# Start-up of the input stage: modulation slab loads, their buffers, the first two tile turns and the split of the input weights

A Trainium2 kernel in raw Bass, reviewed for correctness before it was run.

## The reference

~~~python
import math
import jax, jax.numpy as jnp
from jax import lax
import numpy as np
D_MODEL = 1024
BATCH = 1
SEQ = 512
DEPTH = 1
DEC_BATCH = 1
DEC_SEQ = 1024
PAST_LEN = 128
N_HEADS_ATTN = 8
QK_NOPE_DIM = 64
QK_ROPE_DIM = 32
V_HEAD_DIM = 64
Q_LORA_RANK = 256
KV_LORA_RANK = 128
ROPE_THETA = 10000.0
Q_BLOCK = 128
D_ATTN = N_HEADS_ATTN * V_HEAD_DIM
N_HEADS_SSD = 8
SSD_HEAD_DIM = 64
D_SSD = N_HEADS_SSD * SSD_HEAD_DIM
SSD_GROUPS = 2
D_STATE = 64
D_CONV = 5
CHUNK = 128
CONV_DIM = D_SSD + 2 * SSD_GROUPS * D_STATE
D_MIX = D_ATTN + D_SSD
D_IN_PROJ = Q_LORA_RANK + KV_LORA_RANK + QK_ROPE_DIM + D_SSD + CONV_DIM + 2 * N_HEADS_SSD
N_EXPERTS = 16
CAPACITY_FACTOR = 2
D_EXPERT = 2048
N_MOD = 6
EPS = 1e-6
kernel_name = 'hymba_mla_ssd_ec_moe_encoder'
def _rms(x):
    xf = x.astype(jnp.float32)
    return xf * lax.rsqrt(jnp.mean(xf * xf, axis=-1, keepdims=True) + EPS)
def _rmsnorm(x, w):
    return (_rms(x) * w.astype(jnp.float32)).astype(x.dtype)
def _rope_tables(seq, dtype):
    pos = jnp.arange(seq, dtype=jnp.float32)
    inv = 1.0 / (ROPE_THETA ** (jnp.arange(0, QK_ROPE_DIM, 2, dtype=jnp.float32) / QK_ROPE_DIM))
    ang = pos[:, None] * inv[None, :]
    return jnp.cos(ang).astype(dtype), jnp.sin(ang).astype(dtype)
def _rope(x, cos, sin):
    x1, x2 = jnp.split(x, 2, axis=-1)
    return jnp.concatenate([x1 * cos - x2 * sin, x2 * cos + x1 * sin], axis=-1)
def _mla(cq, ckv, kr, q_norm_w, w_uq, kv_norm_w, w_ukv, attn_norm_w):
    b, s, _ = cq.shape
    cos, sin = _rope_tables(s, cq.dtype)
    q = (_rmsnorm(cq, q_norm_w) @ w_uq).reshape(b, s, N_HEADS_ATTN, QK_NOPE_DIM + QK_ROPE_DIM)
    q_nope, q_rope = jnp.split(q, [QK_NOPE_DIM], axis=-1)
    q_rope = _rope(q_rope, cos[:, None, :], sin[:, None, :])
    kv = (_rmsnorm(ckv, kv_norm_w) @ w_ukv).reshape(b, s, N_HEADS_ATTN, QK_NOPE_DIM + V_HEAD_DIM)
    k_nope, v = jnp.split(kv, [QK_NOPE_DIM], axis=-1)
    k_rope = _rope(kr, cos, sin)
    scale = (QK_NOPE_DIM + QK_ROPE_DIM) ** -0.5
    nb = s // Q_BLOCK
    def to_blocks(t):
        return jnp.moveaxis(t.reshape(b, nb, Q_BLOCK, N_HEADS_ATTN, t.shape[-1]), 1, 0)
    def attend(blk):
        qn, qr = blk
        sc = jnp.einsum('bqhd,bkhd->bhqk', qn, k_nope) + jnp.einsum('bqhr,bkr->bhqk', qr, k_rope)
        p = jax.nn.softmax(sc.astype(jnp.float32) * scale, axis=-1).astype(v.dtype)
        return jnp.einsum('bhqk,bkhd->bqhd', p, v)
    o = lax.map(attend, (to_blocks(q_nope), to_blocks(q_rope)))
    o = jnp.moveaxis(o, 0, 1).reshape(b, s, D_ATTN)
    return _rmsnorm(o, attn_norm_w)
def _dwconv(u, w, bias):
    out = lax.conv_general_dilated(u, w[:, None, :], window_strides=(1,),
                                   padding=[(D_CONV // 2, D_CONV // 2)],
                                   dimension_numbers=('NWC', 'WIO', 'NWC'),
                                   feature_group_count=u.shape[-1])
    return out + bias
def _ssd_scan(x, dt, a, bm, cm):
    b, l, nh, p = x.shape
    g, n = bm.shape[2], bm.shape[3]
    r = nh // g
    nc = l // CHUNK
    x = x.astype(jnp.float32).reshape(b, nc, CHUNK, g, r, p)
    dt = dt.reshape(b, nc, CHUNK, g, r)
    bm = bm.astype(jnp.float32).reshape(b, nc, CHUNK, g, n)
    cm = cm.astype(jnp.float32).reshape(b, nc, CHUNK, g, n)
    cs = jnp.cumsum(dt * a.reshape(g, r), axis=2)
    lower = jnp.tril(jnp.ones((CHUNK, CHUNK), bool))[None, None, :, :, None, None]
    seg = cs[:, :, :, None] - cs[:, :, None, :]
    decay_in = jnp.exp(jnp.where(lower, seg, -jnp.inf))
    cb = jnp.einsum('bcqgn,bcsgn->bcqsg', cm, bm)
    m = cb[..., None] * decay_in * dt[:, :, None]
    y_diag = jnp.einsum('bcqsgr,bcsgrp->bcqgrp', m, x)
    decay_out = jnp.exp(cs[:, :, -1:] - cs)
    states = jnp.einsum('bcsgn,bcsgr,bcsgrp->bcgrpn', bm, decay_out * dt, x)
    chunk_decay = jnp.exp(cs[:, :, -1])
    def step(carry, inp):
        st, dec = inp
        return carry * dec[..., None, None] + st, carry
    init = jnp.zeros((b, g, r, p, n), jnp.float32)
    _, s_in = lax.scan(step, init, (jnp.moveaxis(states, 1, 0), jnp.moveaxis(chunk_decay, 1, 0)))
    s_in = jnp.moveaxis(s_in, 0, 1)
    y_off = jnp.einsum('bcqgn,bcgrpn->bcqgrp', cm, s_in) * jnp.exp(cs)[..., None]
    return (y_diag + y_off).reshape(b, l, nh, p)
def _ssd_mixer(z, xbc, dt_raw, conv_w, conv_b, a_log, dt_bias, d_skip, ssd_norm_w):
    b, s, _ = z.shape
    f32 = jnp.float32
    xbc = jax.nn.silu(_dwconv(xbc, conv_w, conv_b))
    xs, bm, cm = jnp.split(xbc, [D_SSD, D_SSD + SSD_GROUPS * D_STATE], axis=-1)
    xh = xs.reshape(b, s, N_HEADS_SSD, SSD_HEAD_DIM)
    bm = bm.reshape(b, s, SSD_GROUPS, D_STATE)
    cm = cm.reshape(b, s, SSD_GROUPS, D_STATE)
    dt = jax.nn.softplus(dt_raw.astype(f32).reshape(b, s, 2, N_HEADS_SSD) + dt_bias.astype(f32))
    a = -jnp.exp(a_log.astype(f32))
    flip = lambda t: jnp.flip(t, axis=1)
    y_fwd = _ssd_scan(xh, dt[:, :, 0], a[0], bm, cm)
    y_bwd = flip(_ssd_scan(flip(xh), flip(dt[:, :, 1]), a[1], flip(bm), flip(cm)))
    y = y_fwd + y_bwd + d_skip.astype(f32)[:, None] * xh.astype(f32)
    y = y.reshape(b, s, D_SSD) * jax.nn.silu(z.astype(f32))
    y = _rms(y.reshape(b, s, SSD_GROUPS, D_SSD // SSD_GROUPS)).reshape(b, s, D_SSD)
    return (y * ssd_norm_w.astype(f32)).astype(z.dtype)
def _ec_moe(h, w_router, w_gate, w_up, w_down):
    b, s, d = h.shape
    t = b * s
    tok = h.reshape(t, d)
    aff = jax.nn.softmax((tok @ w_router).astype(jnp.float32), axis=-1)
    cap = max(1, CAPACITY_FACTOR * t // N_EXPERTS)
    gate, idx = lax.top_k(aff.T, cap)
    xe = tok[idx]
    hid = jax.nn.silu(jnp.einsum('ecd,edf->ecf', xe, w_gate)) * jnp.einsum('ecd,edf->ecf', xe, w_up)
    ye = jnp.einsum('ecf,efd->ecd', hid, w_down) * gate[..., None].astype(h.dtype)
    out = jnp.zeros_like(tok).at[idx.reshape(-1)].add(ye.reshape(-1, d))
    return out.reshape(b, s, d)
def _layer(x, c, w_ada, b_ada, norm1_w, w_in, q_norm_w, w_uq, kv_norm_w, w_ukv, attn_norm_w,
           conv_w, conv_b, a_log, dt_bias, d_skip, ssd_norm_w, w_out, norm2_w,
           w_router, w_gate, w_up, w_down):
    mod = jax.nn.silu(c) @ w_ada + b_ada
    sh1, sc1, g1, sh2, sc2, g2 = jnp.split(mod[:, None, :], N_MOD, axis=-1)
    h = _rmsnorm(x, norm1_w) * (1.0 + sc1) + sh1
    proj = h @ w_in
    offs = np.cumsum([Q_LORA_RANK, KV_LORA_RANK, QK_ROPE_DIM, D_SSD, CONV_DIM]).tolist()
    cq, ckv, kr, z, xbc, dt_raw = jnp.split(proj, offs, axis=-1)
    y_attn = _mla(cq, ckv, kr, q_norm_w, w_uq, kv_norm_w, w_ukv, attn_norm_w)
    y_ssd = _ssd_mixer(z, xbc, dt_raw, conv_w, conv_b, a_log, dt_bias, d_skip, ssd_norm_w)
    x = x + g1 * (jnp.concatenate([y_attn, y_ssd], axis=-1) @ w_out)
    h = _rmsnorm(x, norm2_w) * (1.0 + sc2) + sh2
    return x + g2 * _ec_moe(h, w_router, w_gate, w_up, w_down)
def setup_inputs(seed: int = 0) -> dict:
    key = jax.random.key(seed)
    ks = jax.random.split(key, 32)
    f32 = jnp.float32
    nrm = lambda k, shape, sc: jax.random.normal(k, shape, f32) * sc
    gain = lambda k, shape: 1.0 + 0.05 * jax.random.normal(k, shape, f32)
    L = DEPTH
    dt0 = jnp.exp(jax.random.uniform(ks[14], (L, 2, N_HEADS_SSD), f32, math.log(1e-3), math.log(1e-1)))
    return {
        'x_prompt': nrm(ks[0], (BATCH, SEQ, D_MODEL), 1.0),
        'x_sample': nrm(ks[1], (DEC_BATCH, DEC_SEQ, D_MODEL), 1.0),
        'c_prompt': nrm(ks[2], (BATCH, D_MODEL), 1.0),
        'c_sample': nrm(ks[3], (DEC_BATCH, D_MODEL), 1.0),
        'w_ada': nrm(ks[4], (L, D_MODEL, N_MOD * D_MODEL), 0.5 * D_MODEL ** -0.5),
        'b_ada': nrm(ks[5], (L, N_MOD * D_MODEL), 0.01),
        'norm1_w': gain(ks[6], (L, D_MODEL)),
        'w_in': nrm(ks[7], (L, D_MODEL, D_IN_PROJ), D_MODEL ** -0.5),
        'q_norm_w': gain(ks[8], (L, Q_LORA_RANK)),
        'w_uq': nrm(ks[9], (L, Q_LORA_RANK, N_HEADS_ATTN * (QK_NOPE_DIM + QK_ROPE_DIM)), Q_LORA_RANK ** -0.5),
        'kv_norm_w': gain(ks[10], (L, KV_LORA_RANK)),
        'w_ukv': nrm(ks[11], (L, KV_LORA_RANK, N_HEADS_ATTN * (QK_NOPE_DIM + V_HEAD_DIM)), KV_LORA_RANK ** -0.5),
        'attn_norm_w': gain(ks[12], (L, D_ATTN)),
        'conv_w': nrm(ks[13], (L, D_CONV, CONV_DIM), D_CONV ** -0.5),
        'conv_b': nrm(ks[15], (L, CONV_DIM), 0.01),
        'a_log': jnp.log(jax.random.uniform(ks[16], (L, 2, N_HEADS_SSD), f32, 1.0, 16.0)),
        'dt_bias': dt0 + jnp.log(-jnp.expm1(-dt0)),
        'd_skip': gain(ks[17], (L, N_HEADS_SSD)),
        'ssd_norm_w': gain(ks[18], (L, D_SSD)),
        'w_out': nrm(ks[19], (L, D_MIX, D_MODEL), D_MIX ** -0.5),
        'norm2_w': gain(ks[20], (L, D_MODEL)),
        'w_router': nrm(ks[21], (L, D_MODEL, N_EXPERTS), D_MODEL ** -0.5),
        'w_gate': nrm(ks[22], (L, N_EXPERTS, D_MODEL, D_EXPERT), D_MODEL ** -0.5),
        'w_up': nrm(ks[23], (L, N_EXPERTS, D_MODEL, D_EXPERT), D_MODEL ** -0.5),
        'w_down': nrm(ks[24], (L, N_EXPERTS, D_EXPERT, D_MODEL), D_EXPERT ** -0.5),
        'final_norm_w': gain(ks[25], (D_MODEL,)),
    }
def reference(x_prompt, x_sample, c_prompt, c_sample, w_ada, b_ada, norm1_w, w_in,
              q_norm_w, w_uq, kv_norm_w, w_ukv, attn_norm_w, conv_w, conv_b, a_log,
              dt_bias, d_skip, ssd_norm_w, w_out, norm2_w, w_router, w_gate, w_up,
              w_down, final_norm_w):
    layer_params = (w_ada, b_ada, norm1_w, w_in, q_norm_w, w_uq, kv_norm_w, w_ukv, attn_norm_w,
                    conv_w, conv_b, a_log, dt_bias, d_skip, ssd_norm_w, w_out, norm2_w,
                    w_router, w_gate, w_up, w_down)
    def trunk(x, c):
        for i in range(DEPTH):
            x = _layer(x, c, *[prm[i] for prm in layer_params])
        return _rmsnorm(x, final_norm_w)
    y_prompt = trunk(x_prompt, c_prompt)
    y_sample = trunk(x_sample, c_sample)
    return (y_prompt, y_sample)
_drawn_inputs = setup_inputs
def setup_inputs(seed=0):
    import zlib
    import numpy as np
    out = dict(_drawn_inputs(seed))
    spreads = {}
    factors = {'b_ada': 3.719,
     'norm1_w': 3.203,
     'q_norm_w': 8.0,
     'kv_norm_w': 4.241,
     'attn_norm_w': 5.35,
     'conv_b': 8.0,
     'd_skip': 148.817,
     'ssd_norm_w': 4.385,
     'norm2_w': 5.853}
    for name, (base, spread) in spreads.items():
        noise = np.random.default_rng([zlib.crc32(name.encode()), seed]).standard_normal(out[name].shape)
        drawn = base * np.exp(spread * noise) if base else spread * noise
        out[name] = __import__('jax').numpy.asarray(drawn.astype(out[name].dtype))
    for name, factor in factors.items():
        out[name] = (out[name] * factor).astype(out[name].dtype)
    return out
~~~

## The kernel before

This version passed the check below.

Parts that the change does not touch are left out, as marked.

~~~python
from contextlib import ExitStack
import concourse.bass as bass
from concourse import mybir
ALU = mybir.AluOpType
ACT = mybir.ActivationFunctionType
AX_X = mybir.AxisListType.X
F32 = mybir.dt.float32
U32 = mybir.dt.uint32
F32R = mybir.dt.float32r
P = 128
D = 1024
KD = D // P
T_OF = (512, 1024)
NT = sum(T_OF) // P
TILES = ((0, 4), (4, 12))
NH, DN, DR, DV = 8, 64, 32, 64
DQK = DN + DR
QL, KVL = 256, 128
NS, HP, DS = 8, 64, 64
DSSD = NS * HP
CONV = DSSD + 2 * 2 * DS
KC = CONV // P
TAPS = 5
NAT = QL + KVL + DR
Z0, X0, DT0 = NAT, NAT + DSSD, NAT + DSSD + CONV
DIN = DT0 + 2 * NS
NE, FE = 16, 2048
CAP = (64, 128)
EPS = 1e-6
SCALE = float(DQK) ** -0.5
SPANS = ((0, 2, 0), (2, 4, 0), (4, 10, 1), (10, 12, 1))
COLS = {}
# ... lines 33 to 37 left out
NCOL = _at
ROW_DTB, ROW_ALOG, ROW_D, NROW = 0, 16, 32, 40
M_ID, M_LE, M_GT, M_GE, M_LT, M_ONE = range(6)
D_CSF, D_CSB, D_OUTF, D_OUTB, D_TOT = range(5)
R_Z, R_XN, R_CB, R_CT, R_SF, R_SB = 0, 512, 1024, 1280, 1408, 1664
R_DT = 1920
RW = 1984
N_LATER = TILES[1][1] - TILES[1][0]
# ... lines 46 to 83 left out
class Core:
    def __init__(self, nc, ctx, io):
        self.nc, self.ctx, self.io = nc, ctx, io
        self.banks = ctx.enter_context(nc.psum_tensor("banks", [P, 8 * 512], F32))
# ... lines 88 to 106 left out
    def sbuf(self, name, shape, dtype=F32):
        return self.ctx.enter_context(self.nc.sbuf_tensor(name, shape, dtype))
    def small(self, name, shape, dtype=F32):
        return self.stage.enter_context(self.nc.sbuf_tensor(name, shape, dtype))
# ... lines 111 to 114 left out
    def sem(self, name):
        if name not in self.sems:
            self.sems[name] = self.nc.alloc_semaphore(name)
# ... lines 118 to 132 left out
    def dram(self, name, shape):
        return self.nc.dram_tensor(name, shape, F32, kind="Internal").ap()
# ... lines 135 to 151 left out
ARENA = 44032
A_KT, A_WUQ, A_V = 0, 8192, 9728
A_KN, A_JUNKM, A_MIXT = 13824, 15360, 15872
A_QN, A_CN, A_CT2, A_ROT = 17920, 19456, 20224, 20992
A_REC, A_CBDT, A_QT = 21504, 25472, 27520
A_KROT, A_MODT, A_E = 29568, 29824, 29952
A_LATER = 31168
A_SLAB = A_NAT = A_LATER
A_P, A_PT, A_O, A_Y, A_OT = 35264, 37312, 39360, 41408, 43456
SLABS = 4
def mod_rows(nc, bank, silu, slab, k0, k1):
    for k in range(k0, k1):
        for q in range(4):
            mm = nc.tensor.matmul(bank[32 * q:32 * q + 2, 0:P], silu[:, k, :], slab[:, k, P * q:P * q + P],
                                  start=(k == 0), stop=(k == KD - 1))
    return mm
def mod_columns(nc, core, bank, slab):
    b0, _ = COLS["b_ada"]
    bias = core.cols[:, bass.ds(slab * 4 + b0, 4)].unsqueeze(2).broadcast_to([P, 4, 2])
    return nc.vector.tensor_tensor(core.mod[:, bass.ds(slab * 4, 4), :],
                                   bank[:, 0:P].rearrange("p (q c) -> p q c", q=4)[:, :, 0:2], bias, ALU.add)
def modulated_gain(nc, core, order, name, out, at):
    n0, n1 = COLS[name]
    gain = core.cols[:, n0:n1].unsqueeze(2).broadcast_to([P, KD, 2])
    order.link(nc.vector.tensor_scalar(out[:], core.mod[:, at:at + KD, :], 1.0, None, ALU.add))
    order.link(nc.vector.tensor_tensor(out[:], out[:], gain, ALU.mult))
def load_tile(sp, dst, x_of, g, request, sem):
    return sp.dma_start(dst, x_of[request][0][bass.ds((g - TILES[request][0]) * P, P), :]).then_inc(sem, 16)
NPAIR = NT // 2
LATE_ODD = (NT - 3, NT - 1)
L_DT, L_Z, L_X = NAT, NAT + 16, NAT + 16 + DSSD
F_X, F_XB1, F_XC, F_XCT, F_XNAT, F_CB, F_XW, F_BN = 0, 2048, 3608, 5144, 6680, 7192, 7704, 8728
F_SOFT, F_W, F_NAT, F_Z, F_DOUT = 8984, 9176, 9216, 9632, 10144
F_SB, F_BTZ, F_CARRY, F_STEPS, F_DTR, F_APOS = 10240, 12032, 12544, 13056, 13312, 13376
F_KJUNK, F_KT4, F_KSS = F_XC, F_XC + 1024, F_XC + 768
F_SLAB, F_RAW_NZ, F_RAW_X = 2048, (10240, 2048, 3904), (10240, 6144)
FRONT = 13392
E_FULL, E_XB0 = 0, 1024
E_RAW_NZ, E_RAW_DT, E_MODT = 0, 1856, 1984
E_NAT, E_WUKV, E_CQ = 0, 640, 1664
E_SUMS, E_XT = 0, 768
EARLY = 2584
def rope(eng, link, out1, out2, x1, x2, cos, sin, t):
    eng.tensor_tensor(t[0], x1, cos, ALU.mult)
    eng.tensor_tensor(t[1], x2, sin, ALU.mult)
    eng.tensor_tensor(t[2], x2, cos, ALU.mult)
    link(eng.tensor_tensor(t[3], x1, sin, ALU.mult))
    eng.tensor_tensor(out1, t[0], t[1], ALU.subtract)
    return eng.tensor_tensor(out2, t[2], t[3], ALU.add)
class EarlyKeys:
    def __init__(self, core, F):
        A, E, sem = core.lasting, core.early, core.sem
        self.core, self.nc, self.sem = core, core.nc, sem
        self.lat = E.at(E_NAT, TILES[0][1], NAT - QL)
# ... lines 206 to 236 left out
    def load_weight(self, sp):
# ... lines 238 to 240 left out
        for name, n in (("ssd_z_out", 16), ("ssd_x_out", 16), ("ssd_cb_out0", 16), ("ssd_ct_out0", 16), ("ssd_steps_out0", 16),
                        ("ssd_sf_out0", 32), ("ssd_sb_out0", 16)):
            sp.wait_ge(sem(name), n)
        sp.dma_start(core.lasting.at(A_REC, RW), core.ssd_in[TILES[0][0]]).then_inc(sem("ssd_tile_in0"), 16)
    def steps(self, dve):
        nc, kept = self.nc, self.core.kept
        high, low = kept["steps_high"], kept["steps_low"]
        dve.wait_ge(self.sem("z_mm"), NT)
        dve.wait_ge(self.sem("ssd_tile_in0"), 16)
        nc.vector.tensor_copy(high[:, 0], self.dta).then_inc(self.steps_high, 1)
        dve.wait_ge(self.steps_high, 1)
        nc.vector.tensor_tensor(low[:, 0], self.dta, high[:, 0].bitcast(F32), ALU.subtract).then_inc(self.steps_done, 1)
    def terms(self, pool, turns, d):
        core, kept = self.core, self.core.kept
# ... lines 255 to 395 left out
def inputs(core, A):
    nc, io, sem = core.nc, core.io, core.sem
    hT, w_hi, w_lo = core.h_parts, *core.w_in
    x = [A.at(F_X + D * j, D) for j in range(2)]
    E = core.early
    full, junk = E.at(E_FULL, KD, P), E.at(E_FULL, D)
    xb = [E.at(E_XB0, KC, 260), A.at(F_XB1, KC, 260)]
    xc = [A.at(F_X if p == NPAIR - 1 else F_XC, KC, 256) for p in range(NPAIR)]
    xct = [A.at(F_XCT + KC * P * j, KC, P) for j in range(2)]
    cbuf = [A.at(F_CB + 256 * j, 256) for j in range(2)]
    z_s, nat_s = A.at(F_Z, DSSD), A.at(F_NAT, NAT)
    xnat = [A.at(F_X + 3 * DSSD if t in LATE_ODD else F_XNAT, DSSD) for t in range(NT)]
    xw = A.at(F_XW, 2, DSSD)
    bn = [A.at(F_BN + P * j, P) for j in range(2)]
    btz = [A.at(F_BTZ + 256 * j, 2, P) for j in range(2)]
    carry = [A.at(F_CARRY + 256 * j, 256) for j in range(2)]
    sb = A.at(F_SB, 7, 256)
    soft = [A.at(F_SOFT + 32 * i, 2, 16) for i in range(6)]
    dtr = [A.at(F_DTR + 32 * b, 2, 16) for b in range(2)]
    steps = [A.at(F_STEPS + 128 * b, 2, 4, 16) for b in range(2)]
    dout, w = A.at(F_DOUT, 3, 2, 16), A.at(F_W, 2, 16)
    a_pos = A.at(F_APOS, 16)
    slab = [A.at(F_SLAB + 4096 * s, KD, 512) for s in range(2)]
    raw_nz = [E.at(E_RAW_NZ, 2, X0)] + [A.at(at, 2, X0) for at in F_RAW_NZ]
    raw_x = [A.at(at, 4, CONV) for at in F_RAW_X]
    raw_dt = E.at(E_RAW_DT, KD, 16)
    pieces = [(slice(2 * i, 2 * i + 2), raw_nz[i], ((0, 0, Z0), (L_Z, Z0, X0))) for i in range(4)]
    pieces.insert(2, (slice(0, KD), raw_dt, ((L_DT, 0, 16),)))
    pieces += [(slice(4 * i, 4 * i + 4), raw_x[i], ((L_X, 0, CONV),)) for i in range(2)]
    rows = [E.at(E_MODT + P * b, P) for b in range(2)]
    ss, lnv, rstd = (core.small(f"in_{n}", [P, 2]) for n in ("ss", "ln", "rstd"))
    tot = core.tot
    b_T, b_N, b_Z, b_X, b_S1, b_S2, b_S3 = (core.ps[0], core.ps[1], core.ps[2], core.ps[3:5], core.ps[5], core.ps[6], core.ps[7])
    heads = lambda t: t.rearrange("p (h e) -> p h e", h=NS)
    consts_in, silu_c, cleared = sem("consts_in"), sem("silu_c"), sem("eps_and_mod_cleared")
    slab_in = [sem(f"ada_slab_in{s}") for s in range(SLABS)]
    rows_mm, rows_out, mod_turned, mod_ready = sem("mod_rows_mm"), sem("mod_rows_out"), sem("mod_turned"), sem("mod_ready")
    x_in = [sem(f"x_in{j}") for j in range(2)]
    piece_in = [sem(f"w_in_piece{i}") for i in range(7)]
    w_high, w_low = sem("w_in_high"), sem("w_in_low")
    x_order, rstd_done, xn_order, xn_ready = sem("x_act_order"), sem("x_rstd"), sem("x_rstd_order"), sem("xn_ready")
    turned, sh_act, sh_dve, high_done, low_done = (
        sem(n) for n in ("xn_turned", "h_full_act", "h_full_dve", "h_high", "h_low"))
    xbc_mm, xb_done, halo_done = sem("xbc_mm"), sem("xbc_done"), sem("xbc_halo")
# ... lines 440 to 453 left out
    def starts(t):
        return t in (TILES[0][0], TILES[1][0])
    def ends(t):
        return t + 1 in (TILES[0][1], TILES[1][1])
    def has(t):
        return 0 <= t < NT
    def slot(t):
        return t - TILES[request(t)][0] - 1
    def joined(p):
        return 0 < p < NPAIR and request(2 * p) == request(2 * p - 1)
    def decay_bank(p):
        return b_T if p == NPAIR - 1 else b_S1
    early = EarlyKeys(core, A)
    with nc.Block() as block:
        @block.sync
        def _(sp):
            for name, t in (("p_masks", core.masks), ("p_cols", core.cols), ("p_rows", core.rows), ("p_rope", core.rope)):
                sp.dma_start(t[:], io[name]).then_inc(consts_in, 16)
            w_ada = io["w_ada"][0].rearrange("(k p) n -> p k n", p=P)
            w_in = io["w_in"][0].rearrange("(k p) n -> p k n", p=P)
            x_of = (io["x_prompt"], io["x_sample"])
            def load_slab(s):
                if s > 1:
                    sp.wait_ge(rows_mm, s - 1)
                sp.dma_start(slab[s % 2], w_ada[:, :, s * 512:s * 512 + 512]).then_inc(slab_in[s], 16)
            def load_nz(i, piece):
                sp.dma_start(raw_nz[i], w_in[:, 2 * i:2 * i + 2, 0:X0]).then_inc(piece_in[piece], 16)
            for t in range(2):
                load_tile(sp, x[t], x_of, t, 0, x_in[t])
            load_slab(0)
            load_nz(0, 0)
            load_slab(1)
            load_nz(1, 1)
            sp.dma_start(raw_dt, w_in[:, :, DT0:DIN]).then_inc(piece_in[2], 16)
            load_slab(2)
            load_slab(3)
            sp.wait_ge(rows_mm, 3)
            load_nz(2, 3)
            load_nz(3, 4)
            sp.wait_ge(w_low, 2)
            sp.dma_start(raw_x[0], w_in[:, 0:4, X0:DT0]).then_inc(piece_in[5], 16)
            sp.wait_ge(rows_mm, SLABS)
            sp.dma_start(raw_x[1], w_in[:, 4:8, X0:DT0]).then_inc(piece_in[6], 16)
            def load_x(t):
                if has(t):
                    sp.wait_ge(turned, 2 * (t - 2) + 2)
                    load_tile(sp, x[t % 2], x_of, t, request(t), x_in[t % 2])
            def store_nat(t):
                sp.wait_ge(nat_free, t + 1)
                sp.dma_start(core.nat[t], nat_s).then_inc(nat_out, 16)
            def store_z(t):
                sp.wait_ge(z_free, t + 1)
                sp.dma_start(core.ssd_in[t][:, R_Z:R_XN], z_s).then_inc(z_out, 16)
            def store_steps(t):
# ... lines 508 to 571 left out
        def _(act):
            act.wait_ge(consts_in, 64)
            nc.scalar.activation(core.silu_c[:], core.cols[:, 0:2 * KD].rearrange("p (r k) -> p k r", r=2),
                                 ACT.Silu).then_inc(silu_c, 1)
            act.preload_act_table_set("natural_log_exp_and_others")
            nc.scalar.activation(a_pos, core.rows[:, ROW_ALOG:ROW_ALOG + 16], ACT.Exp).then_inc(a_done, 1)
            def stats(t):
                if has(t):
                    j = t % 2
                    act.wait_ge(x_in[j], 16 * (t // 2) + 16)
                    act.wait_ge(low_done, t // 2 * 2)
                    nc.scalar.activation(w_lo[:, 0, 0:D] if t < 2 else junk, x[j], ACT.Square, accum_out=ss[:, j:j + 1]).then_inc(x_order, 1)
# ... lines 584 to 587 left out
                    if t > 1:
                        act.wait_ge(xn_ready, t - 1)
                    nc.scalar.activation(rstd[:, j:j + 1], lnv[:, j:j + 1], ACT.Exp, scale=-0.5).then_inc(rstd_done, 1)
            def shift(t):
                if has(t):
                    r = request(t)
# ... lines 594 to 596 left out
                    for k in range(4):
                        ins = nc.scalar.activation(full[:, k, :], b_T[:, k * P:(k + 1) * P], ACT.Identity,
                                                   bias=core.mod[:, k, r:r + 1], scale=core.scale1[:, k, r:r + 1])
                    ins.then_inc(sh_act, 1)
            def high(t):
                if has(t):
                    p = t // 2
                    act.wait_ge(sh_act, t + 1)
                    act.wait_ge(sh_dve, t + 1)
                    if p > 1:
                        act.wait_ge(z_mm, 2 * p - 2)
                        act.wait_ge(xbc_mm, 3 * p - 3)
                    nc.scalar.activation(hT[p % 2][:, :, 0, t % 2 * P:t % 2 * P + P], full, ACT.Copy).then_inc(high_done, 1)
            def weight(i):
                ks, src, parts = pieces[i]
                act.wait_ge(piece_in[i], 16)
                for at, lo, hi in parts:
                    ins = nc.scalar.activation(w_hi[:, ks, at:at + hi - lo], src[:, :, lo:hi], ACT.Copy)
# ... lines 615 to 673 left out
            def take_x(t):
                if has(t):
                    act.wait_ge(xt_mm, t + 1)
                    if t:
                        act.wait_ge(xw_done, 2 * t if t < NT - 3 else 2 * t - 2)
                    if t == NT - 1:
                        act.wait_ge(xn_out_late, 16)
                    elif t and t not in LATE_ODD:
                        act.wait_ge(xn_out, 16 * min(t, NT - 3))
                    nc.scalar.activation(xnat[t], b_S1, ACT.Copy).then_inc(xnat_done, 1)
            act.wait_ge(cleared, 1)
            stats(0)
            stats(1)
            for i in range(3):
                weight(i)
            act.wait_ge(w_low, 1)
            shift(0)
            weight(3)
            high(0)
            weight(4)
            shift(1)
            high(1)
            weight(5)
            take_nat(0)
            weight(6)
            stats(2)
            stats(3)
            take_z(0)
            take_nat(1)
            take_z(1)
            for t in (2, 3):
                shift(t)
                high(t)
            act.preload_act_table_set("natural_log_exp_and_others")
            stats(4)
            stats(5)
            for p in range(1, NPAIR):
                a, q, last = 2 * p, p - 1, p == NPAIR - 1
                shift(a + 2)
                act.preload_act_table_set("natural_log_exp_and_others")
                soft_exp(q)
                high(a + 2)
                soft_log(q)
                shift(a + 3)
                high(a + 3)
                decays(q)
                first_tap(q)
# ... lines 721 to 760 left out
        def _(dve):
            order = Order(dve, sem("in_dve_order"))
            nc.vector.memset(core.eps[:, 0:1], EPS)
            nc.vector.memset(core.eps[:, 1:2], 1.0).then_inc(cleared, 1)
            nc.vector.memset(b_X[0][:, 0:P], 0.0)
            nc.vector.memset(b_X[1][:, 0:P], 0.0).then_inc(cleared, 1)
            def normalise(t):
                if has(t):
                    j = t % 2
                    dve.wait_ge(rstd_done, t + 1)
                    nc.vector.tensor_scalar(x[j], x[j], rstd[:, j:j + 1], None, ALU.mult).then_inc(xn_ready, 1)
            def shift(t):
                if has(t):
                    r = request(t)
                    dve.wait_ge(turned, 2 * t + 2)
                    for k in range(4, KD):
                        ins = nc.vector.tensor_scalar(full[:, k, :], b_T[:, (k - 4) * P:(k - 3) * P],
                                                      core.scale1[:, k, r:r + 1], core.mod[:, k, r:r + 1], ALU.mult, ALU.add)
                    ins.then_inc(sh_dve, 1)
            def low(t):
                if has(t):
                    dve.wait_ge(high_done, t + 1)
                    high = hT[t // 2 % 2][:, :, 0, t % 2 * P:t % 2 * P + P]
                    nc.vector.tensor_tensor(hT[t // 2 % 2][:, :, 1, t % 2 * P:t % 2 * P + P], full, high.bitcast(F32),
                                            ALU.subtract).then_inc(low_done, 1)
            def weight(i):
                dve.wait_ge(w_high, i + 1)
                ks, src, parts = pieces[i]
                for at, lo, hi in parts:
# ... lines 790 to 792 left out
            def take_xbc(p, i):
                n = 3 * p + i
                dve.wait_ge(xbc_mm, n + 1)
                nc.vector.tensor_copy(xb[p % 2][:, 2 * i:2 * i + 2, 2:258],
                                      b_X[n % 2].rearrange("p (c t) -> p c t", c=2)).then_inc(xb_done, 1)
            def halo(p):
                dve.wait_ge(xb_done, 3 * p + 3)
# ... lines 800 to 892 left out
            def scan(t):
                if has(t):
# ... lines 895 to 898 left out
                    if ends(t):
                        if has(t + 1):
                            nc.vector.memset(carry[n], 0.0).then_inc(carry_zero, 1)
                        nc.vector.tensor_copy(sb[:, slot(t), :], b_S3[:, 256:512]).then_inc(scan_done, 1)
                    else:
                        if starts(t):
# ... lines 905 to 911 left out
                        for h in range(4):
                            ins = nc.vector.scalar_tensor_tensor(
                                out=carry[n][:, 64 * h:64 * h + 64], in0=carry[j][:, 64 * h:64 * h + 64],
                                scalar=tot[:, t, 0, h:h + 1], in1=b_S3[:, 64 * h:64 * h + 64], op0=ALU.mult, op1=ALU.add)
                        ins.then_inc(scan_done, 1)
            def carries(t):
# ... lines 918 to 928 left out
                                                       op1=ALU.add).then_inc(sem(f"back_order{r}"), 1)
                dve.wait_ge(sem(f"back_order{r}"), 4 * (hi - lo - 2))
                dve.sem_inc(back_done, 1)
            dve.wait_ge(consts_in, 64)
            for s in range(SLABS):
                dve.wait_ge(rows_mm, s + 1)
                if s > 1:
                    dve.wait_ge(mod_turned, s - 1)
                nc.vector.tensor_copy(rows[s % 2], b_X[s % 2][:, 0:P]).then_inc(rows_out, 1)
                if s:
                    dve.wait_ge(mod_turned, s)
                    mod_columns(nc, core, core.ps[5 + (s - 1) % 2], s - 1)
                if s == 1:
                    normalise(0)
                    normalise(1)
            dve.wait_ge(mod_turned, SLABS)
            order.link(mod_columns(nc, core, core.ps[5 + (SLABS - 1) % 2], SLABS - 1))
            modulated_gain(nc, core, order, "norm1", core.scale1, KD)
            dve.sem_inc(mod_ready, 1)
            for i in range(3):
                weight(i)
            shift(0)
            weight(3)
            low(0)
            weight(4)
            shift(1)
            low(1)
            weight(5)
            weight(6)
            dve.wait_ge(w_low, 7)
            for t in btz:
                nc.vector.memset(t[0:64, 1, :], 0.0)
                nc.vector.memset(t[64:128, 0, :], 0.0)
            nc.vector.memset(carry[0], 0.0).then_inc(carry_zero, 1)
            normalise(2)
            normalise(3)
            take_xbc(0, 0)
            shift(2)
            low(2)
            take_xbc(0, 1)
            shift(3)
            low(3)
            take_xbc(0, 2)
            halo(0)
            normalise(4)
            normalise(5)
            for p in range(1, NPAIR):
                a, q, last = 2 * p, p - 1, p == NPAIR - 1
# ... lines 977 to 1019 left out
            take_cb(NT - 1)
            scan(NT - 2)
            weigh(NT - 1)
            scan(NT - 1)
            back(1)
        @block.tensor
        def _(pe):
            def rows_to_columns(s):
                pe.wait_ge(rows_out, s + 1)
                nc.tensor.transpose(core.ps[5 + s % 2][:, 0:P], rows[s % 2], core.ident).then_inc(mod_turned, 1)
            def turn(t, half):
                if has(t):
                    if half:
                        pe.wait_ge(sh_act, t + 1)
                    else:
                        pe.wait_ge(xn_ready, t + 1)
                        pe.wait_ge(sh_dve, t)
                    for k in range(4):
                        mm = nc.tensor.transpose(b_T[:, k * P:(k + 1) * P], x[t % 2][:, (4 * half + k) * P:(4 * half + k + 1) * P],
                                                 core.ident)
                    mm.then_inc(turned, 1)
            def terms(out, pairs, first=False):
                for k in range(KD):
                    if first:
                        pe.wait_ge(w_low, (3, 3, 4, 5)[k // 2])
                    for n, (a, b) in enumerate(pairs(k)):
                        mm = nc.tensor.matmul(out, a, b, start=(k == 0 and n == 0), stop=(k == KD - 1 and n == 2))
                return mm
            def xbc(p, c):
                n = 3 * p + c // 2
                if c % 2 == 0:
# ... lines 1051 to 1053 left out
                    if n > 1:
                        pe.wait_ge(xb_done, n - 1)
                    elif p == 0:
                        pe.wait_ge(w_low, 7)
                cols = slice(L_X + c * P, L_X + c * P + P)
                mm = terms(b_X[n % 2][:, 256 * (c % 2):256 * (c % 2) + 256],
                           lambda k: ((w_hi[:, k, cols], hT[p % 2][:, k, 0, :]), (w_hi[:, k, cols], hT[p % 2][:, k, 1, :]),
                                      (w_lo[:, k, cols], hT[p % 2][:, k, 0, :])))
                if c % 2:
                    mm.then_inc(xbc_mm, 1)
            def by_token(t, out, cols):
                high, low = (hT[t // 2 % 2][:, :, part, t % 2 * P:t % 2 * P + P] for part in range(2))
                return terms(out, lambda k: ((high[:, k, :], w_hi[:, k, cols]), (high[:, k, :], w_lo[:, k, cols]),
                                             (low[:, k, :], w_hi[:, k, cols])), t == 0)
# ... lines 1068 to 1105 left out
            def chunk_state(t):
                if has(t):
# ... lines 1108 to 1111 left out
                    for d in range(2):
                        for grp in range(2):
                            mm = nc.tensor.matmul(b_S3[64 * grp:64 * grp + 64, 256 * d:256 * d + 256],
                                                  bn[t % 2][:, 64 * grp:64 * grp + 64], xw[:, d, 256 * grp:256 * grp + 256],
                                                  start=True, stop=True)
                    mm.then_inc(st_mm, 1)
            def channels(p):
                for c in range(KC):
                    xbc(p, c)
                    if c < 4:
                        turn(2 * p + 2 + c // 2, c % 2)
                    if c in (0, 2):
                        chunk_state(2 * p - 4 + c // 2)
                    if c == 4:
                        decays(p - 1)
            pe.wait_ge(silu_c, 1)
            pe.wait_ge(cleared, 2)
            for s in range(SLABS):
                pe.wait_ge(slab_in[s], 16)
                if s > 1:
                    pe.wait_ge(rows_out, s - 1)
                mod_rows(nc, b_X[s % 2], core.silu_c, slab[s % 2], 0, KD).then_inc(rows_mm, 1)
                if s:
                    rows_to_columns(s - 1)
            rows_to_columns(SLABS - 1)
            for t in range(2):
                for half in range(2):
                    turn(t, half)
            for t in range(2):
                nat(t)
                zed(t)
            channels(0)
            for p in range(1, NPAIR):
                a = 2 * p
                channels(p)
                nat(a)
                zed(a)
                nat(a + 1)
                chunk(a - 2)
                zed(a + 1)
# ... lines 1152 to 1302 left out
def mixers(core, A, r, own_keys, ahead):
# ... lines 1304 to 1381 left out
    def on_sp(sp):
        sp.wait_ge(sem(f"ssd_sb_out{r}"), 16)
        def load_cq(g, j):
            if not (isinstance(g, int) and g < 2):
                sp.wait_ge(cq_normed, g - 1)
            sp.dma_start(cq[j], core.nat[bass.ds(g, 1), :, 0:QL].rearrange("o p c -> p (o c)")).then_inc(cq_in[j], 16)
        def load_tile(g, j):
            if not (isinstance(g, int) and g < 2):
                sp.wait_ge(gated, g - 1)
# ... lines 1391 to 1395 left out
        def store(g, j):
            sp.wait_ge(y_mixed, g + 1)
            sp.wait_ge(o_mixed, g + 1)
            sp.dma_start(core.mixed[bass.ds(g, 1)].rearrange("o p c -> p (o c)"),
                         mix[j].rearrange("p c t -> p (c t)")).then_inc(mix_out[j], 16)
        def load_slab(n):
            if not (isinstance(n, int) and n == 0):
                sp.wait_ge(late_mm, n)
            sp.dma_start(slab, w_ada[:, :, bass.ds(n * 512 + 2048, 512)]).then_inc(slab_in, 16)
        def first():
            if r:
# ... lines 1407 to 1699 left out
    def on_pe(pe):
# ... lines 1701 to 1796 left out
        def late_products(n):
            pe.wait_ge(slab_in, n * 16 + 16)
            for k in range(KD):
                for q in range(4):
# ... lines 1801 to 1932 left out
A_WO, A_MT, A_WR = 0, 9216, 10240
A_LOG = 10496
A_OX = 11776
A_GROW = A_OX + 9216
A_AFF = A_GROW + 2048
A_RANK = A_AFF + 1024
OUT = A_RANK + 6 * 128
def aff_rows(A, n):
    return A.at(A_AFF + 512 * n, 512)
def row_of(nc, bank, columns, k, request, ident):
    return nc.tensor.matmul(bank[:, k % 4 * P:(k % 4 + 1) * P], columns.broadcast_to([P, P]), ident,
                            start=True, stop=True)
def output(core, A):
# ... lines 1946 to 1974 left out
    with nc.Block() as block:
# ... lines 1976 to 2010 left out
        def _(act):
            def stats(g, j, r):
# ... lines 2013 to 2018 left out
                nc.scalar.activation(rstd[:, j:j + 1], ln[:, j:j + 1], ACT.Exp, scale=-0.5).then_inc(rstd_done, 1)
            def shift(g, j, r):
                act.wait_ge(turned, g + 1)
                for k in range(4):
# ... lines 2023 to 2029 left out
            def take_parts(g, j, r):
                act.wait_ge(logit_parts, g + 1)
                nc.scalar.activation(parts[j], core.ps[4][:, 0:P], ACT.Copy).then_inc(parts_done, 1)
            def high(g, j, r):
                act.wait_ge(mt_in[j], (g - j) * 8 + 16)
                if not (isinstance(g, int) and g < 2):
# ... lines 2036 to 2047 left out
        def _(dve):
# ... lines 2049 to 2055 left out
            def residual(g, j, r):
# ... lines 2057 to 2066 left out
                ins.then_inc(gated, 1)
                dve.wait_ge(x_in[j], (g - j) * 8 + 16)
                dve.wait_ge(gated, g + 1)
                nc.vector.tensor_tensor(x2[j], x2[j], x[j], ALU.add).then_inc(x2_done, 1)
            def norm(g, j, r):
# ... lines 2072 to 2076 left out
                nc.vector.tensor_scalar(xn[j], x2[j], rstd[:, j:j + 1], None, ALU.mult).then_inc(xn_done, 1)
            def shift(g, j, r):
                dve.wait_ge(turned, g + 1)
                for k in range(4, KD):
# ... lines 2081 to 2094 left out
            def affinities(g, j, r):
# ... lines 2096 to 2100 left out
                nc.vector.tensor_copy(aff[row:row + NE, at:at + P], core.ps[5][0:NE, 0:P]).then_inc(aff_done, 1)
            def low(g, j, r):
                dve.wait_ge(mt_high, g + 1)
                nc.vector.tensor_tensor(mt_parts[j][:, 1], mt[j], mt_parts[j][:, 0].bitcast(F32), ALU.subtract
# ... lines 2105 to 2111 left out
            for r in range(2):
                for half in range(2):
                    dve.wait_ge(rows_mm, 2 * r + half + 1)
                    nc.vector.tensor_copy(gate_row[:, r, 512 * half:512 * half + 512], core.ps[2 + 2 * r + half]
                                          ).then_inc(rows_done, 1)
# ... lines 2117 to 2191 left out
        def _(pe):
            for r in range(2):
                for half in range(2):
                    for k in range(4 * half, 4 * half + 4):
                        mm = row_of(nc, core.ps[2 + 2 * r + half], core.mod[:, 2 * KD + k, r:r + 1], k, r, core.ident)
                    mm.then_inc(rows_mm, 1)
            def project(half, g, j, ks):
                cols = slice(512 * half, 512 * half + 512)
# ... lines 2200 to 2213 left out
            def second_half(g, j, r):
                project(1, g, j, range(8)).then_inc(proj_mm, 1)
            def turn(g, j, r):
                if isinstance(g, int) and g == 0:
                    pe.wait_ge(rows_done, 4)
# ... lines 2219 to 2250 left out
CT = sum(CAP)
SPLIT = ((1, 0, CAP[1]), (0, CAP[1], CT))
FS = FE // 512
UNITS = [(kind, fc) for fc in range(4) for kind in (0, 1)] + [(2, fc) for fc in range(4)]
NU = len(UNITS)
PAIRS = [(kind, half) for half in range(2) for kind in (0, 1)] + [(2, 0), (2, 1)]
E_WEIGHT, E_IOTA, E_SLOT = E_XT, E_XT + 1024, E_XT + 1152
E_STAT = E_XT + 1168
BY_ACT = (1, 3, 5, 7)
LEAD, LEAD_HIGH = 8, 10
BEFORE_LOW, BEFORE_HIGH = 3, 6
def experts(core, A):
# ... lines 2263 to 2287 left out
    STEPS = 4 * FS
# ... lines 2289 to 2323 left out
    with nc.Block() as block:
# ... lines 2325 to 2370 left out
        def _(pool):
# ... lines 2372 to 2383 left out
            def scatter(e):
# ... lines 2385 to 2391 left out
                for b in range(2):
                    wait_apart(pool, y_done[b], e + 1, sem("experts_pool_turns"))
                    nc.gpsimd.indirect_dma_start(core.residual, bass.IndirectOffsetOnAxis(ap=rows_out[b][:, 0:1], axis=0),
                                                 y[b][:], None, compute_op=ALU.add).then_inc(y_out[b], 16)
            def turn(e):
                wait_apart(pool, x_turned, e * TURNS + TURNS, sem("experts_pool_turns"))
                gather(e + 1)
# ... lines 2399 to 2403 left out
            for n in BY_ACT:
                pool.wait_ge(scaled_done, BY_ACT.index(n) + 1)
                pool.wait_ge(out_dve, len([m for m in range(n + 2) if m not in BY_ACT]))
                nc.gpsimd.tensor_tensor(res[n], res[n], weight, ALU.mult).then_inc(out_pool, 1)
        @block.scalar
        def _(act):
# ... lines 2410 to 2477 left out
        def _(dve):
# ... lines 2479 to 2550 left out
            def body(e, before, after):
                for n in range(FS * NU):
# ... lines 2553 to 2559 left out
                    if kind == 1:
# ... lines 2561 to 2566 left out
                        full = h[:, fc % 2]
                        nc.vector.tensor_tensor(full, sil[:, fc % 2], sums[:, 1, fc % 2], ALU.mult).then_inc(hid_order, 1)
                        dve.wait_ge(hid_order, e * (2 * STEPS) + (2 * step + 1))
                        nc.vector.tensor_copy(h_parts[:, fc, 0:CT], full).then_inc(hid_order, 1)
                        dve.wait_ge(hid_order, e * (2 * STEPS) + (2 * step + 2))
                        for at, (_, c0, c1) in zip((CT + CAP[0], CT), SPLIT):
# ... lines 2573 to 2601 left out
            def add_last(n):
                dve.wait_ge(tail_in[n // 4], 16)
                dve.wait_ge(last_mm, n + 1)
                nc.vector.tensor_tensor(res[n], res[n], tail_bank(n), ALU.add).then_inc(last_added, 1)
            def normalise(n):
                dve.wait_ge(root, n + 2)
                nc.vector.reciprocal(rstd[:, n:n + 1], rms[:, n:n + 1]).then_inc(rstd_done, 1)
# ... lines 2609 to 2722 left out
SHARED = 8192
AFTER_INPUTS = ("w_ukv_in", "w_uq_in", "cq_in0", "cq_in1", "ssd_tile_in0", "ssd_sb_out0", "ssd_sb_out1",
# ... lines 2725 to 2727 left out
AFTER_ATTEND = ("mix_stored0", "mix_stored1", "mixed_in0", *(f"w_out_in{k}" for k in range(8)))
def encoder_layer(nc, io):
    with ExitStack() as ctx:
        core = Core(nc, ctx, io)
        def run(stages, *sizes):
            with ExitStack() as memory:
                parts = [(memory.enter_context(nc.sbuf_tensor(f"arena_{stages[0].__name__}", [P, size], F32)), size)
# ... lines 2735 to 2738 left out
        with ExitStack() as both:
            core.early = Arena((both.enter_context(nc.sbuf_tensor("h_or_keys_or_sums", [P, EARLY], F32)), EARLY))
            with ExitStack() as first:
                core.h_parts = [first.enter_context(nc.sbuf_tensor(f"h_parts{b}", [P, KD, 2, 256], F32R)) for b in range(2)]
                core.w_in = [first.enter_context(nc.sbuf_tensor(f"w_in_{n}", [P, KD, DIN], F32R)) for n in ("high", "low")]
            shared = (both.enter_context(nc.sbuf_tensor("keys_or_w_out", [P, SHARED], F32)), SHARED)
            with ExitStack() as weights:
                lasting = [shared, (weights.enter_context(nc.sbuf_tensor("attention", [P, A_LATER - SHARED], F32)), A_LATER - SHARED)]
                core.kept = {name: weights.enter_context(nc.sbuf_tensor(name, shape, dtype)) for name, shape, dtype in (
# ... lines 2748 to 2757 left out
_BIG = ["x_prompt", "x_sample", "w_ada", "w_in", "w_uq", "w_ukv", "w_out", "w_router", "w_gate", "w_up", "w_down"]
_OUTS = [("y_prompt", (1, 512, 1024)), ("y_sample", (1, 1024, 1024))]
# ... lines 2760 to 2776 left out
def kernel(**inputs):
# ... lines 2778 to 2783 left out
    io = {n: nc.dram_tensor(n, a.shape, mybir.dt.from_np(a.dtype), kind="ExternalInput").ap() for n, a in arrays.items()}
    for name, shape in _OUTS:
        io[name] = nc.dram_tensor(name, shape, F32, kind="ExternalOutput").ap()
# ... lines 2787 to 2790 left out
~~~

## The change

The change shortens the start of the input stage by letting all four modulation slabs load at once. Two of them borrow the memory that later holds the split activations, so no slab load waits for an earlier product. The turns of the first tile move forward, and the second half of the first two tiles' turns gets its own PSUM bank so that it no longer waits for ScalarE to empty the first. Weight pieces are reordered around the first two shifts, and the two raw convolution-weight buffers swap places so that each load can start as soon as its region is free.

~~~diff
--- before.py
+++ after.py
@@ -183,9 +183,9 @@
 F_X, F_XB1, F_XC, F_XCT, F_XNAT, F_CB, F_XW, F_BN = 0, 2048, 3608, 5144, 6680, 7192, 7704, 8728
 F_SOFT, F_W, F_NAT, F_Z, F_DOUT = 8984, 9176, 9216, 9632, 10144
 F_SB, F_BTZ, F_CARRY, F_STEPS, F_DTR, F_APOS = 10240, 12032, 12544, 13056, 13312, 13376
 F_KJUNK, F_KT4, F_KSS = F_XC, F_XC + 1024, F_XC + 768
-F_SLAB, F_RAW_NZ, F_RAW_X = 2048, (10240, 2048, 3904), (10240, 6144)
+F_SLAB, F_RAW_NZ, F_RAW_X = 2048, (10240, 2048, 3904), (6144, 10240)
 FRONT = 13392
 E_FULL, E_XB0 = 0, 1024
 E_RAW_NZ, E_RAW_DT, E_MODT = 0, 1856, 1984
 E_NAT, E_WUKV, E_CQ = 0, 640, 1664
@@ -414,9 +414,9 @@
     dtr = [A.at(F_DTR + 32 * b, 2, 16) for b in range(2)]
     steps = [A.at(F_STEPS + 128 * b, 2, 4, 16) for b in range(2)]
     dout, w = A.at(F_DOUT, 3, 2, 16), A.at(F_W, 2, 16)
     a_pos = A.at(F_APOS, 16)
-    slab = [A.at(F_SLAB + 4096 * s, KD, 512) for s in range(2)]
+    slab = [t.at(at + 4096 * s, KD, 512) for t, at in ((A, F_SLAB), (core.lasting, 0)) for s in range(2)]
     raw_nz = [E.at(E_RAW_NZ, 2, X0)] + [A.at(at, 2, X0) for at in F_RAW_NZ]
     raw_x = [A.at(at, 4, CONV) for at in F_RAW_X]
     raw_dt = E.at(E_RAW_DT, KD, 16)
     pieces = [(slice(2 * i, 2 * i + 2), raw_nz[i], ((0, 0, Z0), (L_Z, Z0, X0))) for i in range(4)]
@@ -462,8 +462,10 @@
     def joined(p):
         return 0 < p < NPAIR and request(2 * p) == request(2 * p - 1)
     def decay_bank(p):
         return b_T if p == NPAIR - 1 else b_S1
+    def late_half(t):
+        return b_T if t > 1 else b_S3
     early = EarlyKeys(core, A)
     with nc.Block() as block:
         @block.sync
         def _(sp):
@@ -472,28 +474,25 @@
             w_ada = io["w_ada"][0].rearrange("(k p) n -> p k n", p=P)
             w_in = io["w_in"][0].rearrange("(k p) n -> p k n", p=P)
             x_of = (io["x_prompt"], io["x_sample"])
             def load_slab(s):
-                if s > 1:
-                    sp.wait_ge(rows_mm, s - 1)
-                sp.dma_start(slab[s % 2], w_ada[:, :, s * 512:s * 512 + 512]).then_inc(slab_in[s], 16)
+                sp.dma_start(slab[s], w_ada[:, :, s * 512:s * 512 + 512]).then_inc(slab_in[s], 16)
             def load_nz(i, piece):
                 sp.dma_start(raw_nz[i], w_in[:, 2 * i:2 * i + 2, 0:X0]).then_inc(piece_in[piece], 16)
-            for t in range(2):
-                load_tile(sp, x[t], x_of, t, 0, x_in[t])
-            load_slab(0)
+            for s in range(SLABS - 1):
+                load_slab(s)
+            load_tile(sp, x[0], x_of, 0, 0, x_in[0])
+            load_slab(SLABS - 1)
+            load_tile(sp, x[1], x_of, 1, 0, x_in[1])
             load_nz(0, 0)
-            load_slab(1)
+            sp.dma_start(raw_dt, w_in[:, :, DT0:DIN]).then_inc(piece_in[2], 16)
             load_nz(1, 1)
-            sp.dma_start(raw_dt, w_in[:, :, DT0:DIN]).then_inc(piece_in[2], 16)
-            load_slab(2)
-            load_slab(3)
-            sp.wait_ge(rows_mm, 3)
+            sp.wait_ge(rows_mm, 1)
             load_nz(2, 3)
             load_nz(3, 4)
+            sp.wait_ge(rows_mm, 2)
+            sp.dma_start(raw_x[0], w_in[:, 0:4, X0:DT0]).then_inc(piece_in[5], 16)
             sp.wait_ge(w_low, 2)
-            sp.dma_start(raw_x[0], w_in[:, 0:4, X0:DT0]).then_inc(piece_in[5], 16)
-            sp.wait_ge(rows_mm, SLABS)
             sp.dma_start(raw_x[1], w_in[:, 4:8, X0:DT0]).then_inc(piece_in[6], 16)
             def load_x(t):
                 if has(t):
                     sp.wait_ge(turned, 2 * (t - 2) + 2)
@@ -683,16 +682,17 @@
                     nc.scalar.activation(xnat[t], b_S1, ACT.Copy).then_inc(xnat_done, 1)
             act.wait_ge(cleared, 1)
             stats(0)
             stats(1)
-            for i in range(3):
-                weight(i)
+            weight(0)
+            weight(1)
             act.wait_ge(w_low, 1)
             shift(0)
+            weight(2)
+            high(0)
             weight(3)
-            high(0)
+            shift(1)
             weight(4)
-            shift(1)
             high(1)
             weight(5)
             take_nat(0)
             weight(6)
@@ -773,9 +773,9 @@
                 if has(t):
                     r = request(t)
                     dve.wait_ge(turned, 2 * t + 2)
                     for k in range(4, KD):
-                        ins = nc.vector.tensor_scalar(full[:, k, :], b_T[:, (k - 4) * P:(k - 3) * P],
+                        ins = nc.vector.tensor_scalar(full[:, k, :], late_half(t)[:, (k - 4) * P:(k - 3) * P],
                                                       core.scale1[:, k, r:r + 1], core.mod[:, k, r:r + 1], ALU.mult, ALU.add)
                     ins.then_inc(sh_dve, 1)
             def low(t):
                 if has(t):
@@ -937,22 +937,23 @@
                 nc.vector.tensor_copy(rows[s % 2], b_X[s % 2][:, 0:P]).then_inc(rows_out, 1)
                 if s:
                     dve.wait_ge(mod_turned, s)
                     mod_columns(nc, core, core.ps[5 + (s - 1) % 2], s - 1)
-                if s == 1:
+                if s == 2:
                     normalise(0)
-                    normalise(1)
             dve.wait_ge(mod_turned, SLABS)
             order.link(mod_columns(nc, core, core.ps[5 + (SLABS - 1) % 2], SLABS - 1))
             modulated_gain(nc, core, order, "norm1", core.scale1, KD)
             dve.sem_inc(mod_ready, 1)
-            for i in range(3):
-                weight(i)
+            normalise(1)
+            weight(0)
             shift(0)
+            weight(1)
+            weight(2)
+            low(0)
             weight(3)
-            low(0)
+            shift(1)
             weight(4)
-            shift(1)
             low(1)
             weight(5)
             weight(6)
             dve.wait_ge(w_low, 7)
@@ -1028,15 +1029,18 @@
                 pe.wait_ge(rows_out, s + 1)
                 nc.tensor.transpose(core.ps[5 + s % 2][:, 0:P], rows[s % 2], core.ident).then_inc(mod_turned, 1)
             def turn(t, half):
                 if has(t):
-                    if half:
+                    if not half:
+                        pe.wait_ge(xn_ready, t + 1)
+                        pe.wait_ge(sh_dve if t > 2 else sh_act, t)
+                    elif t > 1:
                         pe.wait_ge(sh_act, t + 1)
                     else:
-                        pe.wait_ge(xn_ready, t + 1)
                         pe.wait_ge(sh_dve, t)
+                    bank = late_half(t) if half else b_T
                     for k in range(4):
-                        mm = nc.tensor.transpose(b_T[:, k * P:(k + 1) * P], x[t % 2][:, (4 * half + k) * P:(4 * half + k + 1) * P],
+                        mm = nc.tensor.transpose(bank[:, k * P:(k + 1) * P], x[t % 2][:, (4 * half + k) * P:(4 * half + k + 1) * P],
                                                  core.ident)
                     mm.then_inc(turned, 1)
             def terms(out, pairs, first=False):
                 for k in range(KD):
@@ -1126,18 +1130,20 @@
                         decays(p - 1)
             pe.wait_ge(silu_c, 1)
             pe.wait_ge(cleared, 2)
             for s in range(SLABS):
+                if s == SLABS - 1:
+                    for half in range(2):
+                        turn(0, half)
                 pe.wait_ge(slab_in[s], 16)
                 if s > 1:
                     pe.wait_ge(rows_out, s - 1)
-                mod_rows(nc, b_X[s % 2], core.silu_c, slab[s % 2], 0, KD).then_inc(rows_mm, 1)
+                mod_rows(nc, b_X[s % 2], core.silu_c, slab[s], 0, KD).then_inc(rows_mm, 1)
                 if s:
                     rows_to_columns(s - 1)
             rows_to_columns(SLABS - 1)
-            for t in range(2):
-                for half in range(2):
-                    turn(t, half)
+            for half in range(2):
+                turn(1, half)
             for t in range(2):
                 nat(t)
                 zed(t)
             channels(0)
~~~

## The check

The check is the build for the chip, then a run in the instruction-level simulator with its race detector on. The run must end, and the outputs must be finite and agree with the reference within bounds. The ways it can end:

A. it passes
B. a data race: two accesses to the same memory (SBUF, PSUM or DRAM) that nothing orders, a PSUM bank conflict among them
C. a semaphore race: a wait that different increments can meet, or an increment or clear that is not ordered with a wait and can change what the wait sees
D. deadlock or hang: instructions wait on each other for ever, whether the build finds the cycle, the simulator stops, or the run times out
E. NaN or inf turns up in an output or on the way
F. wrong values: finite, but they differ from the reference by more than the check allows
G. a read of memory that was never written or still holds another tile's data, or an access out of bounds
H. the build refuses the kernel: no space, an operand or instruction that the hardware rules do not allow, or a check of the builder such as low-precision accumulation
I. the chip stops the program with an error

## The review, before the run

**Slab memory.** `slab[2]` and `slab[3]` are `core.lasting` 0..4096 and 4096..8192. `first` is closed before `keys_or_w_out` is allocated, so these lie on `h_parts0` and `h_parts1`, 4096 floats each. The first later writer is `high(0)`. It waits for `sh_dve`, which DVE raises only after `dve.wait_ge(mod_turned, SLABS)`, so PE has read every slab. Safe. The `stats` junk goes to `w_lo`, beyond 8192. Safe.

**Raw weight buffers.**
- `raw_nz[2]` and `raw_nz[3]` (2048..5760) lie in slab 0, behind `rows_mm` 1.
- `raw_x[0]` (6144..9216) lies in slab 1, behind `rows_mm` 2.
- `raw_x[1]` (10240..13312) covers `raw_nz[1]`. It waits for `w_low` 2, which follows `w_high` 2, so both readers are finished.
- `dtr` (13312) and `a_pos` (13376) start at or past its end.
- The `btz` and `carry` memsets follow `dve.wait_ge(w_low, 7)`, which now must cover piece 6 and does.

**Deadlock.** `normalise(0)` at s=2 needs `mod_turned` 2, which PE gives before `turn(0, 0)`. `mod_rows(3)` follows that turn. ACT's wait for `w_low` 1 is met by DVE `weight(0)`, which needs only `w_high` 1. ACT and DVE both take pieces in the order 0 to 6. DVE `weight(2)` needs ACT past `shift(0)`, which needs nothing later from DVE. No cycle.

**PSUM.** `b_S3` is bank 7, while the modulation uses banks 3 to 6. `turn(1, 0)` waits for `sh_act` 1 before reusing `b_T`, and `turn(1, 1)` waits for `sh_dve` 1 before reusing `b_S3`. `turn(2, 0)` needs only `sh_act` 2, because DVE did not read `b_T` for tile 1. `turn(3, 0)` returns to `sh_dve`. The first `chunk_state` comes after `xn_ready` 3, which DVE raises after `shift(1)`. Safe.

**Semaphores.** `turned` still rises 1..4 in tile order from PE alone. `load_x(2)` at 2 and `load_x(3)` at 4 still mean what they did. Each slab and piece has its own semaphore.

**`full`, the place of least trust.** `full` is E 0..1024 and `raw_nz[0]` is E 0..1856. DVE's `shift` writes `full[:, 4:8]`, which is E 512..1024, and waits only for `turned`.

Before, `turned` 2t+2 carried a chain: `turn(t, 1)` waited for `sh_act` t+1. For tile 0, ACT had first waited for `w_low` 1. For tile 1, ACT's shift must wait for `low_done` 1 (hidden lines, but `full` demands it). DVE therefore learned indirectly that its own earlier reads had finished.

Now `turn(0, 1)` waits for `sh_dve` 0, and `turn(1, 1)` for `sh_dve` 1. Two write-after-read pairs on DVE lose their semaphore order:
- `weight(0)` reads `raw_nz[0]`, and the very next call, `shift(0)`, overwrites E 512..1024. Its `turned` 2 was raised before that weight ran.
- `low(0)` reads all of `full`, then `shift(1)` overwrites the upper half. Between them stand `w_high` 4 and `turned` 4. The first follows `high(0)`, the second `sh_dve` 1 and `sh_act` 1. Neither follows `low_done` 1.

Only program order remains on one engine. The Trainium skill's Vector engine page says that its drain is not a visibility fence for a read after a write on the same engine. It does not say this for a write after a read, so values would probably be right.

The code itself treats such pairs as needing a wait. `dve.wait_ge(w_low, 7)` is DVE waiting on its own counter before memsets over bytes that it only read. The experts' `full = h[:, fc % 2]` alternates buffers between DVE steps. If the detector asks for completion before reuse, it will report `shift(0)` against `weight(0)`. If it accepts program order for this case, nothing else found here fails.

**Numerics and shapes.** The products and their order are unchanged, and the slab shapes fit the arena.

Chances: A 0.39, B 0.51, C 0.02, D 0.03, E 0.01, F 0.02, G 0.01, H 0.01, I 0.00.

Forecast: B

## The result

The version failed with a data race.

~~~text
RaceCondition: Single-core race (core 0)
WRITE(h_or_keys_or_sums) without proper synchronization with prior op READ(h_or_keys_or_sums) which is DVE instruction #18, but this WRITE is only synchronized with DVE instructions through #15.
Prior Instruction I-1017 : DVE TensorTensor out=[dt.float32r@w_in_low_set+432:[[13696, 128], [1712, 2], [1, 512]]] in=[dt.float32@h_or_keys_or_sums_set+416:[[2584, 128], [928, 2], [1, 512]], dt.float32@w_in_high_set+432:[[13696, 128], [1712, 2], [1, 512]]] op=AluOpType.subtract  update:S[w_in_low]++1
Current Instruction I-1019 : DVE TensorScalarPtr wait:S[xn_turned]>=2 out=[dt.float32@h_or_keys_or_sums_set+512:[[2584, 128], [1, 128]]] in=[dt.float32@banks_set+3584:[[4096, 128], [1, 128]], dt.float32@scale1_set+8:[[16, 128], [1, 1]], dt.float32@mod_set+8:[[96, 128], [1, 1]]] op0=AluOpType.mult reverse0=False op1=AluOpType.add reverse1=False apply_transpose=False is_tensor_scalar_addr=False is_scalar_tensor_tensor=False is_tensor_tensor_scan=False negate_second_output=False 
~~~

## The repair

A later version passed the same check. Against the failing version:

~~~diff
--- before.py
+++ after.py
@@ -767,18 +767,22 @@
             def normalise(t):
                 if has(t):
                     j = t % 2
                     dve.wait_ge(rstd_done, t + 1)
                     nc.vector.tensor_scalar(x[j], x[j], rstd[:, j:j + 1], None, ALU.mult).then_inc(xn_ready, 1)
             def shift(t):
                 if has(t):
                     r = request(t)
                     dve.wait_ge(turned, 2 * t + 2)
+                    if t == 0:
+                        dve.wait_ge(w_low, 1)
+                    elif t == 1:
+                        dve.wait_ge(low_done, 1)
                     for k in range(4, KD):
                         ins = nc.vector.tensor_scalar(full[:, k, :], late_half(t)[:, (k - 4) * P:(k - 3) * P],
                                                       core.scale1[:, k, r:r + 1], core.mod[:, k, r:r + 1], ALU.mult, ALU.add)
                     ins.then_inc(sh_dve, 1)
             def low(t):
                 if has(t):
                     dve.wait_ge(high_done, t + 1)
                     high = hT[t // 2 % 2][:, :, 0, t % 2 * P:t % 2 * P + P]
                     nc.vector.tensor_tensor(hT[t // 2 % 2][:, :, 1, t % 2 * P:t % 2 * P + P], full, high.bitcast(F32),
~~~

## Why

**The two accesses.** The Current Instruction writes `h_or_keys_or_sums` at +512 for 128 elements. It reads `banks` at +3584, which is 7 × 512 and so `b_S3`, and it reads `scale1` and `mod` at +8. With two requests per column, +8 is k=4, r=0. Its wait is `S[xn_turned]>=2`, which is `turned` 2·0+2. This is the first product of DVE's `shift(0)`, which writes `full[:, 4, :]`, E 512..640.

The Prior Instruction writes `w_in_low` at +432, which is `L_Z` = 416+16. It reads `h_or_keys_or_sums` at +416 in two rows of step 928. That is `raw_nz[0]`, E 0..1856, in the second part of `weight(0)`, `(L_Z, Z0, X0)`. Its first row covers E 416..928 and contains the written range.

**The count.** Counting the DVE calls from 1:
- the four memsets are 1 to 4;
- the copy of s=0 is 5;
- s=1 gives 6 and 7;
- s=2 gives 8, 9 and `normalise(0)` as 10;
- s=3 gives 11 and 12;
- the last `mod_columns` is 13;
- `modulated_gain` gives 14 and 15;
- `normalise(1)` is 16;
- `weight(0)` gives 17 and 18.

This agrees with the tool's #18 if `dve.sem_inc` is not counted, and #15 is then the last instruction before it that was passed to `order.link`. The body of `Order` is left out, so the reading that its link is DVE's wait on its own counter is inferred from the match.

**What lost the order.** Earlier, `turn(0, 1)` waited for `sh_act` 1, and ACT reached `shift(0)` only after `act.wait_ge(w_low, 1)`. So `turned` 2 told DVE that its own `weight(0)` had completed.

The change gave the second half of the first two turns the branch `else: pe.wait_ge(sh_dve, t)`. For t=0 that wait is for 0 and holds nothing. It also moved both halves of tile 0 ahead of the last `mod_rows`. DVE needs `mod_turned` 4 before it reaches `weight(0)`, so `turned` 2 is raised before that weight runs and cannot order it. Only program order on DVE remains, and the detector does not accept it here.

**The repair.** `if t == 0: dve.wait_ge(w_low, 1)` removes the reported pair. The tool shows `update:S[w_in_low]++1` on the prior instruction, so the wait is for the completion of that very read. It is a real ordering of the two accesses, not a way round the checker. It cannot deadlock, since `weight(0)` stands earlier on the same engine.

`elif t == 1: dve.wait_ge(low_done, 1)` treats a second pair: `low(0)` reads all of `full`, and `shift(1)` overwrites its upper half. In the failing version, `w_high` 4 follows `high(0)`, and `turned` 4 follows `sh_dve` 1 and `sh_act` 1. None of the lines shown carries `low_done` 1. For t>1 `turn` still waits for `sh_act` t+1, so the repair adds nothing there.

**Not involved.** The slabs in `core.lasting`, the swap in `F_RAW_X` and the load order play no part. Bank 7 plays a part only because it let the `sh_act` wait go.

**Not settled.** The tool's message holds one report, so no run shows that the t=1 pair would be reported by itself. No run of the first branch alone is shown. Lines 594 to 596, ACT's waits before its shift, are left out.

## On a chip

Probably only the checker objects: both instructions are on DVE, whose queue is in order, and the reader is issued first. The Trainium skill's page "VectorE: DVE Perf Modes" says the next op normally starts only once the pipe has emptied, but that an op that is not held can start earlier, and its measured same-engine hazard is a read after a write, not this write after a read. No chip run is shown, so harm is neither shown nor excluded.

## The review in hindsight

The review was right and named the reported pair: `weight(0)` reading `raw_nz[0]`, then `shift(0)` writing E 512..1024. The deciding step was to ask what `turned` 2 used to carry. It followed `turn(t, 1)` back to `sh_act`, and from there to ACT's `act.wait_ge(w_low, 1)`, and saw that the new `sh_dve` 0 carries none of it.

Its best evidence that the detector would object was `dve.wait_ge(w_low, 7)`. There the passing kernel makes DVE wait on its own counter before memsets over bytes it had only read. The other example was weak: buffers that alternate in the experts' `full = h[:, fc % 2]` do not show that a wait is needed. The chance of 0.51 for B against 0.39 for A left the checker's rule nearly open, although the first example pointed to it.

The second pair, `low(0)` against `shift(1)`, is the one the repair's t=1 branch orders. No run confirms it as a separate report.

## What to carry to other kernels

When a wait is dropped because its direct reason is gone, list everything else that reached the waiter through it, including news of the waiter's own earlier instructions coming back through another engine. Here, moving a result to another PSUM bank made one wait needless for that bank, but the same wait carried the only semaphore order between a DVE read of one SBUF buffer and a later DVE write of another that shared its bytes. In this report the detector did not take program order on DVE as ordering a write after a read; give such a reuse a wait on the reader's own completion count. A wait whose count works out to 0 on the first trip orders nothing on that trip.
